# Start-up of the kernel: identity and first-norm gain merged into one loaded tile, tensor-engine warm-up matmuls, and a regrouped first gate projection

A Trainium2 kernel in Tile, reviewed for correctness before it was run.

## The reference

~~~python
import math
import jax
import jax.numpy as jnp
from jax import lax
import numpy as np
D_MODEL = 1024
BATCH = 1
SEQ = 256
DEPTH = 2
NORM_EPS = 1e-6
D_FF = 2816
CONV_CH = 1024
CONV_WIDTH = 31
SSM_D_INNER = 1024
SSM_HEAD_DIM = 64
SSM_HEADS = SSM_D_INNER // SSM_HEAD_DIM
SSM_GROUPS = 2
SSM_STATE = 128
SSM_CONV_WIDTH = 4
SSM_CHUNK = 128
SSM_XBC = SSM_D_INNER + 2 * SSM_GROUPS * SSM_STATE
HYB_IN_COLS = 2 * CONV_CH + SSM_D_INNER + SSM_XBC + SSM_HEADS
HYB_MIX_WIDTH = CONV_CH + SSM_D_INNER
ATTN_HEAD_DIM = 64
ATTN_HEADS = 8
DILATED_PATTERNS = ((128, 1), (512, 4), (2048, 16))
ATTN_GROUPS = len(DILATED_PATTERNS)
ATTN_BLOCK = 128
ATTN_QKV_COLS = 3 * ATTN_GROUPS * ATTN_HEADS * ATTN_HEAD_DIM
ATTN_OUT_WIDTH = ATTN_HEADS * ATTN_HEAD_DIM
N_EVEN = (DEPTH + 1) // 2
N_ODD = DEPTH // 2
kernel_name = 'hybrid_conv_ssd_dilated_attn_macaron'
def rms_norm(x, g):
    xf = x.astype(jnp.float32)
    y = xf * lax.rsqrt(jnp.mean(xf * xf, axis=-1, keepdims=True) + NORM_EPS)
    return (y * g.astype(jnp.float32)).astype(x.dtype)
def layer_norm(x, g, b):
    xf = x.astype(jnp.float32)
    xc = xf - jnp.mean(xf, axis=-1, keepdims=True)
    y = xc * lax.rsqrt(jnp.mean(xc * xc, axis=-1, keepdims=True) + NORM_EPS)
    return (y * g.astype(jnp.float32) + b.astype(jnp.float32)).astype(x.dtype)
def swiglu(u, w1, w2):
    gate, up = jnp.split(u @ w1, 2, axis=-1)
    return (jax.nn.silu(gate) * up) @ w2
def causal_depthwise_conv(x, w, b):
    k = w.shape[0]
    y = lax.conv_general_dilated(x, w[:, None, :].astype(x.dtype), window_strides=(1,), padding=[(k - 1, 0)], dimension_numbers=('NWC', 'WIO', 'NWC'), feature_group_count=x.shape[-1])
    return y + b.astype(x.dtype)
def conformer_conv(u, w_dw, b_dw, ln_g, ln_b):
    val, gate = jnp.split(u, 2, axis=-1)
    hid = causal_depthwise_conv(val * jax.nn.sigmoid(gate), w_dw, b_dw)
    return jax.nn.silu(layer_norm(hid, ln_g, ln_b))
def segsum(a):
    t = a.shape[-1]
    strict = jnp.tril(jnp.ones((t, t), dtype=bool), -1)
    incl = jnp.tril(jnp.ones((t, t), dtype=bool), 0)
    ss = jnp.cumsum(jnp.where(strict, a[..., :, None], 0.0), axis=-2)
    return jnp.where(incl, ss, -jnp.inf)
def ssd_chunked(x, a, bm, cm):
    bsz, seq, heads, hd = x.shape
    groups, nst = bm.shape[2], bm.shape[3]
    rep = heads // groups
    nc = seq // SSM_CHUNK
    x = x.reshape(bsz, nc, SSM_CHUNK, groups, rep, hd)
    a = a.reshape(bsz, nc, SSM_CHUNK, groups, rep).transpose(0, 3, 4, 1, 2)
    bm = bm.reshape(bsz, nc, SSM_CHUNK, groups, nst)
    cm = cm.reshape(bsz, nc, SSM_CHUNK, groups, nst)
    a_cum = jnp.cumsum(a, axis=-1)
    decay_in = jnp.exp(segsum(a))
    cb = jnp.einsum('bclgn,bcsgn->bgcls', cm, bm)
    y_diag = jnp.einsum('bgrcls,bcsgrp->bclgrp', cb[:, :, None] * decay_in, x)
    decay_states = jnp.exp(a_cum[..., -1:] - a_cum)
    states = jnp.einsum('bcsgn,bgrcs,bcsgrp->bcgrpn', bm, decay_states, x)
    states = jnp.concatenate([jnp.zeros_like(states[:, :1]), states], axis=1)
    chunk_tot = jnp.pad(a_cum[..., -1], ((0, 0), (0, 0), (0, 0), (1, 0)))
    decay_chunk = jnp.exp(segsum(chunk_tot))
    states = jnp.einsum('bgrzc,bcgrpn->bzgrpn', decay_chunk, states)[:, :-1]
    y_off = jnp.einsum('bclgn,bcgrpn,bgrcl->bclgrp', cm, states, jnp.exp(a_cum))
    return (y_diag + y_off).reshape(bsz, seq, heads, hd)
def mamba2_ssd(z, xbc, dt_raw, conv_w, conv_b, dt_bias, a_log, d_skip, norm_g):
    bsz, seq, _ = z.shape
    xbc = jax.nn.silu(causal_depthwise_conv(xbc, conv_w, conv_b)).astype(jnp.float32)
    xs, bm, cm = jnp.split(xbc, [SSM_D_INNER, SSM_D_INNER + SSM_GROUPS * SSM_STATE], axis=-1)
    xs = xs.reshape(bsz, seq, SSM_HEADS, SSM_HEAD_DIM)
    bm = bm.reshape(bsz, seq, SSM_GROUPS, SSM_STATE)
    cm = cm.reshape(bsz, seq, SSM_GROUPS, SSM_STATE)
    dt = jax.nn.softplus(dt_raw.astype(jnp.float32) + dt_bias.astype(jnp.float32))
    a = -jnp.exp(a_log.astype(jnp.float32))
    y = ssd_chunked(xs * dt[..., None], dt * a, bm, cm) + d_skip.astype(jnp.float32)[:, None] * xs
    y = y.reshape(bsz, seq, SSM_D_INNER) * jax.nn.silu(z.astype(jnp.float32))
    return rms_norm(y, norm_g).astype(z.dtype)
def conv_ssd_mixer(u, w_in, conv_dw_w, conv_dw_b, conv_ln_g, conv_ln_b, ssm_conv_w, ssm_conv_b, ssm_dt_bias, ssm_a_log, ssm_d, ssm_norm_g, w_out):
    proj = u @ w_in
    s0 = 2 * CONV_CH
    s1 = s0 + SSM_D_INNER
    s2 = s1 + SSM_XBC
    conv_in, z, xbc, dt_raw = jnp.split(proj, [s0, s1, s2], axis=-1)
    ya = conformer_conv(conv_in, conv_dw_w, conv_dw_b, conv_ln_g, conv_ln_b)
    yb = mamba2_ssd(z, xbc, dt_raw, ssm_conv_w, ssm_conv_b, ssm_dt_bias, ssm_a_log, ssm_d, ssm_norm_g)
    return jnp.concatenate([ya.astype(u.dtype), yb.astype(u.dtype)], axis=-1) @ w_out
def dilated_window_attention(q, k, v, slopes, window, dilation):
    bsz, seq, heads, dh = q.shape
    n = seq // dilation
    steps = window // dilation
    nb = -(-n // ATTN_BLOCK)
    pad = nb * ATTN_BLOCK - n
    def strided(t):
        t = t.reshape(bsz, n, dilation, heads, dh).transpose(0, 2, 1, 3, 4)
        t = t.reshape(bsz * dilation, n, heads, dh)
        t = jnp.pad(t, ((0, 0), (0, pad), (0, 0), (0, 0)))
        return t.reshape(bsz * dilation, nb, ATTN_BLOCK, heads, dh)
    def with_previous_block(t):
        prev = jnp.pad(t[:, :-1], ((0, 0), (1, 0), (0, 0), (0, 0), (0, 0)))
        return jnp.concatenate([prev, t], axis=2)
    qb = strided(q)
    kb = with_previous_block(strided(k))
    vb = with_previous_block(strided(v))
    scores = jnp.einsum('znqhd,znkhd->znhqk', qb.astype(jnp.float32), kb.astype(jnp.float32)) * (dh ** -0.5)
    qi = jnp.arange(ATTN_BLOCK)[:, None]
    kj = jnp.arange(2 * ATTN_BLOCK)[None, :] - ATTN_BLOCK
    rel = qi - kj
    blk0 = (jnp.arange(nb) * ATTN_BLOCK)[:, None, None]
    valid = (rel >= 0) & (rel <= steps) & (blk0 + kj >= 0)
    bias = -slopes[:, None, None] * (rel * dilation).astype(jnp.float32)
    scores = jnp.where(valid[None, :, None], scores + bias[None, None], -jnp.inf)
    lse = jax.nn.logsumexp(scores, axis=-1)
    probs = jnp.exp(scores - lse[..., None]).astype(v.dtype)
    out = jnp.einsum('znhqk,znkhd->znqhd', probs, vb)
    out = out.reshape(bsz, dilation, nb * ATTN_BLOCK, heads, dh)[:, :, :n]
    out = out.transpose(0, 2, 1, 3, 4).reshape(bsz, seq, heads, dh)
    lse = lse.transpose(0, 1, 3, 2).reshape(bsz, dilation, nb * ATTN_BLOCK, heads)[:, :, :n]
    lse = lse.transpose(0, 2, 1, 3).reshape(bsz, seq, heads)
    return out, lse
def dilated_attention_mixer(u, w_qkv, w_o):
    bsz, seq, _ = u.shape
    qkv = (u @ w_qkv).reshape(bsz, seq, 3, ATTN_GROUPS, ATTN_HEADS, ATTN_HEAD_DIM)
    slopes = jnp.exp2(-8.0 * jnp.arange(1, ATTN_HEADS + 1, dtype=jnp.float32) / ATTN_HEADS)
    outs = []
    lses = []
    for g, (window, dilation) in enumerate(DILATED_PATTERNS):
        o, l = dilated_window_attention(qkv[:, :, 0, g], qkv[:, :, 1, g], qkv[:, :, 2, g], slopes, window, dilation)
        outs.append(o)
        lses.append(l)
    weights = jax.nn.softmax(jnp.stack(lses, axis=0), axis=0)
    merged = jnp.einsum('gblh,gblhd->blhd', weights, jnp.stack(outs, axis=0).astype(jnp.float32))
    return merged.reshape(bsz, seq, ATTN_OUT_WIDTH).astype(u.dtype) @ w_o
def setup_inputs(seed: int = 0) -> dict:
    key = jax.random.key(seed)
    ks = jax.random.split(key, 20)
    def normal(k, shape, scale):
        return jax.random.normal(k, shape, jnp.float32) * scale
    x = normal(ks[0], (BATCH, SEQ, D_MODEL), 1.0)
    norm_g = 1.0 + normal(ks[1], (DEPTH, 6, D_MODEL), 0.05)
    ffn_w1 = normal(ks[2], (DEPTH, 2, D_MODEL, 2 * D_FF), D_MODEL ** -0.5)
    ffn_w2 = normal(ks[3], (DEPTH, 2, D_FF, D_MODEL), D_FF ** -0.5)
    hyb_w_in = normal(ks[4], (N_EVEN, D_MODEL, HYB_IN_COLS), D_MODEL ** -0.5)
    conv_dw_w = normal(ks[5], (N_EVEN, CONV_WIDTH, CONV_CH), CONV_WIDTH ** -0.5)
    conv_dw_b = normal(ks[6], (N_EVEN, CONV_CH), 0.02)
    conv_ln_g = 1.0 + normal(ks[7], (N_EVEN, CONV_CH), 0.05)
    conv_ln_b = normal(ks[8], (N_EVEN, CONV_CH), 0.02)
    ssm_conv_w = normal(ks[9], (N_EVEN, SSM_CONV_WIDTH, SSM_XBC), SSM_CONV_WIDTH ** -0.5)
    ssm_conv_b = normal(ks[10], (N_EVEN, SSM_XBC), 0.02)
    dt0 = jnp.exp(jax.random.uniform(ks[11], (N_EVEN, SSM_HEADS), jnp.float32, math.log(1e-3), math.log(1e-1)))
    ssm_dt_bias = dt0 + jnp.log(-jnp.expm1(-dt0))
    ssm_a_log = jnp.log(jax.random.uniform(ks[12], (N_EVEN, SSM_HEADS), jnp.float32, 1.0, 16.0))
    ssm_d = 1.0 + normal(ks[13], (N_EVEN, SSM_HEADS), 0.1)
    ssm_norm_g = 1.0 + normal(ks[14], (N_EVEN, SSM_D_INNER), 0.05)
    hyb_w_out = normal(ks[15], (N_EVEN, HYB_MIX_WIDTH, D_MODEL), HYB_MIX_WIDTH ** -0.5)
    attn_w_qkv = normal(ks[16], (N_ODD, D_MODEL, ATTN_QKV_COLS), D_MODEL ** -0.5)
    attn_w_o = normal(ks[17], (N_ODD, ATTN_OUT_WIDTH, D_MODEL), ATTN_OUT_WIDTH ** -0.5)
    return {'x': x, 'norm_g': norm_g, 'ffn_w1': ffn_w1, 'ffn_w2': ffn_w2, 'hyb_w_in': hyb_w_in, 'conv_dw_w': conv_dw_w, 'conv_dw_b': conv_dw_b, 'conv_ln_g': conv_ln_g, 'conv_ln_b': conv_ln_b, 'ssm_conv_w': ssm_conv_w, 'ssm_conv_b': ssm_conv_b, 'ssm_dt_bias': ssm_dt_bias, 'ssm_a_log': ssm_a_log, 'ssm_d': ssm_d, 'ssm_norm_g': ssm_norm_g, 'hyb_w_out': hyb_w_out, 'attn_w_qkv': attn_w_qkv, 'attn_w_o': attn_w_o}
def reference(x, norm_g, ffn_w1, ffn_w2, hyb_w_in, conv_dw_w, conv_dw_b, conv_ln_g, conv_ln_b, ssm_conv_w, ssm_conv_b, ssm_dt_bias, ssm_a_log, ssm_d, ssm_norm_g, hyb_w_out, attn_w_qkv, attn_w_o):
    h = x
    for i in range(DEPTH):
        g = norm_g[i]
        h = h + 0.5 * rms_norm(swiglu(rms_norm(h, g[0]), ffn_w1[i, 0], ffn_w2[i, 0]), g[1])
        u = rms_norm(h, g[2])
        j = i // 2
        if i % 2 == 0:
            m = conv_ssd_mixer(u, hyb_w_in[j], conv_dw_w[j], conv_dw_b[j], conv_ln_g[j], conv_ln_b[j], ssm_conv_w[j], ssm_conv_b[j], ssm_dt_bias[j], ssm_a_log[j], ssm_d[j], ssm_norm_g[j], hyb_w_out[j])
        else:
            m = dilated_attention_mixer(u, attn_w_qkv[j], attn_w_o[j])
        h = h + rms_norm(m, g[3])
        h = h + 0.5 * rms_norm(swiglu(rms_norm(h, g[4]), ffn_w1[i, 1], ffn_w2[i, 1]), g[5])
    return h
_drawn_inputs = setup_inputs
def setup_inputs(seed=0):
    import zlib
    import numpy as np
    out = dict(_drawn_inputs(seed))
    spreads = {}
    factors = {'conv_ln_b': 5.765, 'ssm_conv_b': 2.676}
    for name, (base, spread) in spreads.items():
        noise = np.random.default_rng([zlib.crc32(name.encode()), seed]).standard_normal(out[name].shape)
        drawn = base * np.exp(spread * noise) if base else spread * noise
        out[name] = jnp.asarray(drawn.astype(out[name].dtype))
    for name, factor in factors.items():
        out[name] = (out[name] * factor).astype(out[name].dtype)
    return out
~~~

## The kernel before

This version passed the check below.

Parts that the change does not touch are left out, as marked.

~~~python
from contextlib import ExitStack, contextmanager
import numpy as np
import concourse.bass as bass
import concourse.tile as tile
from concourse import mybir
from concourse._compat import with_exitstack
F32 = mybir.dt.float32
F32R = mybir.dt.float32r
BF16 = mybir.dt.bfloat16
AF = mybir.ActivationFunctionType
ALU = mybir.AluOpType
AX = mybir.AxisListType
PSUM = bass.MemoryType.PSUM
P = 128
D = 1024
DFF = 2816
SEQ = 256
NT = SEQ // P
KB = D // P
EPS = 1e-6
NCHUNK = DFF // 256
NEG = -1e30
DILATIONS = ((128, 1), (512, 4), (2048, 16))
RAW_BUFS = 4
W_BUFS = 4
AHEAD = 3
HURRY = 2000
LATE = 800
PIECE = 512
FIRST_PIECES = (512, 512)
FIRST_RANKS = (-1950, -1950)
SECOND = 30
POOL_PIECE = 512
ON_POOL = (1, 1, 1)
CONV = (2000,1600)
GATE = 200
CONV_INIT = (-500, -100)
GPSIMD_UNITS = range(38, 55)
SB_BUFS = {"s": 18, "v": 4, "cv": 5, "pt": 4, "sg": 4, "x": 4, "y0": 2, "y1": 2}
PS_BUFS = {"a": 4, "w": 2, "t": 1, "c": 1}
SMALL = {1: 16, 2: 12, 8: 28, 12: 2, 16: 6, 32: 8}
def _unit_a(cols512):
    a = cols512.reshape(KB, P, 512).transpose(1, 0, 2)
    return [a[:, 0:4].reshape(P, 2048), a[:, 4:8].reshape(P, 2048)]
def _unit_b(cols256):
    return [cols256.reshape(KB, P, 256).transpose(1, 0, 2).reshape(P, 2048)]
def _unit_k(rows256):
    return [rows256.reshape(2, P, D).transpose(1, 0, 2).reshape(P, 2048)]
def _ffn_units(w1, w2):
    def g(c):
        return w1[:, c * 256 : (c + 1) * 256]
    def u(c):
        return w1[:, DFF + c * 256 : DFF + (c + 1) * 256]
    def o(c):
        return _unit_k(w2[c * 256 : (c + 1) * 256])
    out = []
    for c in (0, 1):
        out += _unit_a(np.concatenate([g(c), u(c)], axis=1))
    for c in range(2, NCHUNK):
        out += _unit_b(g(c)) + _unit_b(u(c))
# ... lines 61 to 67 left out
def _hyb_units(w_in, w_out):
# ... lines 69 to 74 left out
    for j in (0, 1):
        out += _unit_a(np.concatenate([gate(j), val(j)], axis=1))
    for j in (2, 3):
        out += _unit_b(gate(j)) + _unit_b(val(j))
    for group, z in ((4, 5), None), ((0, 1), 0), ((2, 3), 1):
        for j in group:
            out += _unit_b(xbc[:, j * 256 : (j + 1) * 256])
        if z is not None:
            out += _unit_a(w_in[:, 2 * D + z * 512 : 2 * D + (z + 1) * 512])
    for j in (4, 5, 6, 7, 0, 1, 2, 3):
# ... lines 85 to 100 left out
def _weight_units(i):
# ... lines 102 to 108 left out
    return out
def _chan(a):
    k, c = a.shape
    return a.reshape(k, c // P, P).transpose(2, 1, 0).reshape(P, -1)
def _shape_consts():
    p = np.arange(P)
    ident = np.eye(P)
    after = (p[:, None] > p[None, :]) * 1.0
    upto = (p[:, None] <= p[None, :]) * 1.0
    tabs = []
    for window, dil in DILATIONS:
        for t in range(NT):
            q = p[:, None] + t * P
            k = np.arange((t + 1) * P)[None, :]
            ok = (q >= k) & (q - k <= window) & ((q - k) % dil == 0)
            tabs.append(np.where(ok, k - q, NEG))
    return np.concatenate([ident, after, upto] + tabs, axis=1).astype(np.float32)
C_ID, C_ORDER, C_TAB = 0, P, 3 * P
N_TAB = 3 * 3 * P
N_CONST = C_TAB + N_TAB
H_DW, H_DB, H_LG, H_LB, H_SW, H_SB = 0, 248, 256, 264, 272, 320
H_SG = 332
N_CHAN = 340
class View:
    def __init__(self, buf, ap, path=()):
        self.buf, self.ap, self.path = buf, ap, path
    def __getitem__(self, key):
# ... lines 136 to 141 left out
    def placed(self):
        ap = self.buf.tile()
# ... lines 144 to 146 left out
    def free_size(self):
        return int(np.prod([n for _, n in self.ap.ap][1:]))
    def pieces(self):
        dims = self.ap.ap[1:]
        at = np.array([self.ap.offset % self.buf.cols])
        for step, n in dims:
            at = (at[:, None] + step * np.arange(n if step else 1)).ravel()
        return np.unique(at // self.buf.grain).tolist()
LINE, LINES = 16, 512
class Buf:
    def __init__(self, kind, shape, dtype, index):
        self.kind, self.shape, self.dtype, self.index = kind, shape, dtype, index
        self.cols = int(np.prod(shape[1:]))
        self.grain = max(1, self.cols // 32)
        self.slot = self.real = None
# ... lines 162 to 164 left out
    def tile(self):
        if self.real is None:
            k = self.kind
            shape = [P, self.cols + k.margin] if k.margin else self.shape
            self.real = k.pool.tile(shape, self.dtype, name=f"{k.name}_{self.index}", tag=f"{k.name}{self.slot}", bufs=1)
        return self.real[:, self.shift : self.shift + self.cols] if self.kind.margin else self.real
class Kind:
    def __init__(self, pool, name, count, psum, margin):
        self.pool, self.name, self.count, self.psum, self.margin = pool, name, count, psum, margin
        self.bufs = []
# ... lines 175 to 177 left out
class Op:
    def __init__(self, index, engine, name, args, kw):
        self.index, self.engine, self.name, self.args, self.kw = index, engine, name, args, kw
        self.deps = {}
        self.bufs = []
        self.rank = index
class Engine:
    def __init__(self, rec, name):
        self.rec, self.name = rec, name
    def __getattr__(self, op):
        return lambda *args, **kw: self.rec.add(self.name, op, args, kw)
class Recorder:
    def __init__(self, tc):
        self.tc = tc
        self.ops = []
# ... lines 193 to 204 left out
    def like(self, shape, dtype):
        key = (*shape, dtype)
        if key not in self.shapes:
            self.shapes[key] = self.tc.nc.dram_tensor(f"like_{len(self.shapes)}", shape, dtype, kind="Internal").ap()
# ... lines 209 to 266 left out
    def schedule(self):
# ... lines 268 to 280 left out
        for o in ops:
            if not waits[o.index]:
                cands[o.engine].append(o)
        left = {}
# ... lines 285 to 315 left out
        while len(order) < len(ops):
# ... lines 317 to 341 left out
            if o.shares_port:
                length += max(0.0, free["gpsimd"] - s)
                held = s + length
            if e == "gpsimd":
                length += max(0.0, held - s)
            free[e] = s + length
# ... lines 348 to 354 left out
            for b in o.bufs:
                b.last = max(b.last, end[o.index])
                left[b] -= 1
                if not left[b]:
                    b.kind.free_at[b.slot] = b.last
                    stale = set(free)
            for u in users[o.index]:
                n = ops[u]
                ready[u] = max(ready[u], end[o.index] + latency(o, n, n.deps[o.index]))
                waits[u] -= 1
                if not waits[u]:
                    cands[n.engine].append(n)
                    stale.add(n.engine)
        return order
    def lay_out(self, order):
        first = {}
        for o in order:
            for b in o.bufs:
                if not b.kind.psum:
                    first.setdefault((b.kind.name, b.slot), b)
        size = lambda b: (b.cols + b.kind.margin) * mybir.dt.size(b.dtype)
        small = sorted((b for b in first.values() if size(b) % LINES and not b.kind.margin), key=size, reverse=True)
        for b in first.values():
            if size(b) % LINES == 0:
                b.tile()
        for b in first.values():
            if b.kind.margin:
                b.tile()
                room = -size(b) % LINES
                for other in list(small):
                    if (n := -(-size(other) // 32) * 32) <= room:
                        other.tile()
# ... lines 387 to 396 left out
RUN = 100000
SWITCH = 280.0
TABLE_LOAD = 1294.0
TABLE_RANKS = 200
GAP = 100.0
PAIRED = True
FIRST = 730.0
DMA_START = 1100.0
DMA_LATENCY = 900.0
LOOK = {"tensor": 50.0, "vector": 100.0, "scalar": 100.0, "gpsimd": 0.0, "sync": 0.0}
TABLES = {AF.Exp: "exp", AF.Silu: "silu", AF.Sigmoid: "sigmoid"}
def cost(op, out):
# ... lines 409 to 412 left out
    if op.engine == "tensor":
# ... lines 414 to 416 left out
        if stationary.ap.dtype == F32R:
            return n / 2.4 + 17.0 if n > 256 else 120.0, 0.0
        if PAIRED and (stationary.ap.ap[0][1] == 64 or stationary.free_size() == 64):
            return max(2 * n / 2.4 + 5.0, 110.0), 0.0
        return 2 * max(2 * n / 2.4 + 2.5, 112.0), 0.0
    psum = any(isinstance(a, View) and a.buf.kind.psum for a in (*op.args, *kw.values()))
    if op.engine == "scalar":
        op.table = TABLES.get(op.args[2])
        views = sum(isinstance(kw.get(k), View) for k in ("bias", "scale")) + ("accum_out" in kw)
        return 0.832 * n + (52.0 if psum else 96.0) + 93.0 * views, 0.0
    if op.engine == "gpsimd":
        if op.name == "memset":
            return 100.0, 0.0
        if n == 1:
            return 515.0, 0.0
        spread = any(isinstance(v, View) and v.ap.ap[-1][0] == 0 for v in kw.values())
        return (1.95 if spread else 2.35) * n + (10.0 if spread else 92.0), 0.0
    if op.engine == "vector":
        op.shares_port = not psum
        if op.name == "tensor_scalar" or op.name == "tensor_copy":
            return (0.52 if not psum else 1.04) * n + (70.0 if n < 64 else 130.0), 0.0
        if op.name == "scalar_tensor_tensor":
            return 1.03 * n + (130.0 if n > 64 and isinstance(kw.get("scalar"), View) else 75.0), 0.0
        if op.name == "bn_aggr":
            return 200.0, 0.0
        if op.name in ("tensor_reduce", "bn_stats"):
            n = op.kw["in_"].free_size()
        return 1.042 * n + 67.0, 0.0
    dst = kw["out"]
    cols = dst.free_size() if isinstance(dst, View) else kw["in_"].free_size()
    return 475.0, cols * P * 4 / 300.0
HANDOVER = {
    ("scalar", "vector"): 145.0,
    ("scalar", "gpsimd"): 190.0,
    ("scalar", "tensor"): 165.0,
    ("vector", "scalar"): 150.0,
    ("vector", "gpsimd"): 280.0,
    ("vector", "tensor"): 200.0,
    ("gpsimd", "vector"): 70.0,
    ("gpsimd", "scalar"): 80.0,
    ("tensor", "scalar"): 250.0,
    ("tensor", "vector"): 240.0,
}
def latency(a, b, read):
    if a.engine == b.engine:
        return (127.0 if a.engine == "vector" else 200.0 if a.engine == "scalar" else 0.0) if read else 0.0
    return HANDOVER.get((a.engine, b.engine), 150.0)
class Kernel:
    def __init__(self, ctx, tc, x, weights, w_dt, gains, chan, heads, dt_bias, consts, out):
        self.tc, self.nc = tc, Recorder(tc)
        self.weights, self.gains = weights, gains
        self.x, self.out = x, out
        self.n = 0
        self.next_unit = 0
        self.use_unit = 0
        self.units = {}
        self.bg = []
        nc = self.nc
        sb = ctx.enter_context(tc.tile_pool(name="sb", bufs=1))
        ps = ctx.enter_context(tc.tile_pool(name="ps", bufs=1, space=PSUM))
        kind = lambda name, count: nc.kind(sb, name, count, margin=LINE if name == "wh" else 0)
        kinds = {"raw": RAW_BUFS, "wh": W_BUFS, "wl": W_BUFS, "g": 2, "junk": 2}
        for name, count in {**kinds, **SB_BUFS, **{f"m{n}": count for n, count in SMALL.items()}}.items():
            kind(name, count)
        for name, count in PS_BUFS.items():
            nc.kind(ps, name, count, psum=True)
        self.kind = kind
        self.h = [self.keep(f"h{t}", [P, D]) for t in range(NT)]
        self.ident = self.keep("ident", [P, P])
        self.order = self.keep("order", [P, 2, P])
        self.consts = consts
        self.gain0 = self.keep("gain0", [P, KB])
        self.mhalf = self.keep("mhalf", [P, 1])
        nc.gpsimd.memset(self.mhalf, -0.5)
        self.mean = self.keep("mean", [P, P])
        nc.gpsimd.memset(self.mean, 1.0 / D)
        self.chan = self.keep("chan", [P, N_CHAN])
        self.heads = self.keep("heads", [P, 2, 16])
        self.dt_bias = self.keep("dtb", [16, 1])
        self.in_small = (chan, heads, dt_bias, w_dt)
    def keep(self, name, shape, dtype=F32):
        self.kind(name, 1)
        return self.nc.tile(name, shape, dtype)
    def slot(self, shape, dtype=F32, tag="s"):
        return self.nc.tile(tag, shape, dtype)
    def sm(self, cols):
        return self.nc.tile(f"m{cols}", [P, cols])
    def ps(self, shape, tag="w"):
        return self.nc.tile(tag, shape)
    def acc_tile(self):
        return [self.ps([P, 512], "a") for _ in range(2)]
    def gain(self, i):
        g = self.slot([P, D], tag="g")
        self.nc.sync.dma_start(out=g, in_=self.gains[i : i + 1, :].partition_broadcast(P).rearrange("p a d -> p (a d)"))
        return g
    def split(self, hi, lo, src, engine=None):
        self.nc.scalar.activation(hi, src, AF.Copy)
        (engine or self.nc.vector).tensor_tensor(out=lo, in0=src, in1=hi.bitcast(F32), op=ALU.subtract)
    def prefetch(self, upto):
        while self.next_unit < min(upto, self.weights.shape[0]):
            i = self.next_unit
            raw = self.slot([P, 2048], tag="raw")
            step = FIRST_PIECES[i] if i < len(FIRST_PIECES) else 2048
            for c in range(0, 2048, step):
                self.nc.sync.dma_start(out=raw[:, c : c + step], in_=self.weights[i][:, c : c + step])
            hi = self.slot([P, 2048], F32R, "wh")
            lo = self.slot([P, 2048], F32R, "wl")
            with self.nc.moved(FIRST_RANKS[i] if i < len(FIRST_PIECES) else LATE):
                engine, step = (self.nc.gpsimd, POOL_PIECE) if i == 1 or i in GPSIMD_UNITS else (self.nc.vector, PIECE)
                if i < len(FIRST_PIECES):
                    step = FIRST_PIECES[i]
                for c in range(0, 2048, step):
                    self.split(*(a[:, c : c + step] for a in (hi, lo, raw)), engine)
            self.units[i] = (hi, lo)
            self.next_unit += 1
    def unit(self, inner):
        i = self.use_unit
        self.use_unit += 1
        self.prefetch(i + 1 + AHEAD)
        hi, lo = self.units.pop(i)
        hi.buf.shift = LINE if inner == 256 else 0
        r = lambda a: a.rearrange("p (k n) -> p k n", n=inner)
        return r(hi), r(lo)
    def mm3(self, out, a, b, start, stop, **kw):
        mm = self.nc.tensor.matmul
        mm(out, a[0], b[0], start=start, stop=False, **kw)
        mm(out, a[0], b[1], start=False, stop=False, **kw)
        mm(out, a[1], b[0], start=False, stop=stop, **kw)
    def transposed_tile(self):
        return [self.slot([P, 2, 2, SEQ], F32R, "x") for _ in range(KB // 2)]
    def xa(self, xT, t, kb):
        return tuple(xT[kb // 2][:, kb % 2, p, t * P : (t + 1) * P] for p in range(2))
    def xb(self, xT, kb):
        return tuple(xT[kb // 2][:, kb % 2, p, :] for p in range(2))
    def x_out(self, xT, t):
        return tuple(lambda j, p=p: xT[j][:, :, p, t * P : (t + 1) * P] for p in range(2))
    def tok_major(self, ps_half, xT, t, units, blocks=range(KB)):
        for kb in blocks:
            hi, lo = units[kb // 4]
            k = kb % 4
            self.mm3(ps_half, self.xa(xT, t, kb), (hi[:, k, :], lo[:, k, :]), kb == 0, kb == KB - 1)
    def feat_major(self, ps, xT, unit, blk):
        hi, lo = unit
        for kb in range(KB):
            w = tuple(a[:, kb, blk * P : (blk + 1) * P] for a in (hi, lo))
            x = self.xb(xT, kb)
            mm = self.nc.tensor.matmul
            mm(ps, w[0], x[0], start=kb == 0, stop=False)
            mm(ps, w[0], x[1], start=False, stop=False)
            mm(ps, w[1], x[0], start=False, stop=kb == KB - 1)
    def by_parts(self, xT, unit, blk, bank, out, scale=1.0):
        nc = self.nc
        hi, lo = unit
        ps = self.ps([P, 2, SEQ], bank)
        for kb in range(KB):
            w = tuple(a[:, kb, blk * P : (blk + 1) * P] for a in (hi, lo))
            x = xT[kb // 2][:, kb % 2]
            nc.tensor.matmul(ps, w[0], x, start=kb == 0, stop=False)
            nc.tensor.matmul(ps[:, 0, :], w[1], x[:, 0, :], start=False, stop=kb == KB - 1)
        nc.scalar.activation(out, ps[:, 1, :], AF.Copy, scale=scale)
        if scale == 1.0:
            nc.vector.tensor_tensor(out=out, in0=ps[:, 0, :], in1=out, op=ALU.add)
        else:
            nc.vector.scalar_tensor_tensor(out=out, in0=ps[:, 0, :], scalar=scale, in1=out, op0=ALU.mult, op1=ALU.add)
    def acc_pairs(self, acc, lhs, unit, kk, start, stop, halves=(0, 1), **kw):
        hi, lo = unit
        for hf in halves:
            c = slice(hf * 512, (hf + 1) * 512)
            self.mm3(acc[hf], lhs, (hi[:, kk, c], lo[:, kk, c]), start, stop, **kw)
    def to_transposed(self, src, hi_of, lo_of, n, banks="tc", gain=None, later=0):
        nc = self.nc
        for q in range(n // 4):
            ps = self.ps([P, 4, P], banks[q])
            with nc.moved(q * later):
                for k in range(4):
                    nc.tensor.transpose(ps[:, k, :], src[q][:, k * P : (k + 1) * P], self.ident)
                if gain is not None:
                    scale = lambda k: gain[:, 4 * q + k : 4 * q + k + 1]
                    for k in range(4):
                        nc.scalar.activation(hi_of(2 * q + k // 2)[:, k % 2, :], ps[:, k, :], AF.Copy, scale=scale(k))
                    for k in range(4):
                        hi, lo = (f(2 * q + k // 2)[:, k % 2, :] for f in (hi_of, lo_of))
                        nc.vector.scalar_tensor_tensor(out=lo, in0=ps[:, k, :], scalar=scale(k), in1=hi.bitcast(F32), op0=ALU.mult, op1=ALU.subtract)
                    continue
            for j in range(2):
# ... lines 602 to 604 left out
    def rstd(self, sums, eps):
# ... lines 606 to 608 left out
        r = self.sm(1)
        nc.gpsimd.tensor_tensor(out=r, in0=v, in1=self.mhalf, op=ALU.pow)
        return r
    def sumsq(self, acc, src, scale):
        junk = self.slot([P, 512], BF16, "junk")
        self.nc.scalar.activation(junk, src, AF.Square, scale=scale, accum_out=acc)
    def post_pre(self, t, y, half, gpost, gpre, xT, last=False):
        with self.nc.moved(-HURRY):
            self._post_pre(t, y, half, gpost, gpre, xT, last)
    def _post_pre(self, t, y, half, gpost, gpre, xT, last):
        nc = self.nc
        f = 2.0 if half else 1.0
        h = self.h[t]
        hs = [slice(hf * 512, (hf + 1) * 512) for hf in range(2)]
        yg = [self.slot([P, 512], tag=f"y{t}") for _ in range(2)]
        if y is not None:
            ss = self.sm(2)
            for hf in range(2):
                self.sumsq(ss[:, hf : hf + 1], y[hf], f / 32.0)
                if hf == 1:
                    r = self.rstd(ss, f * f * EPS)
                nc.vector.tensor_tensor(out=yg[hf], in0=y[hf], in1=gpost[:, hs[hf]], op=ALU.mult)
        s2 = self.sm(2) if gpre is not None else None
        for hf in range(2):
            if y is not None:
                nc.vector.scalar_tensor_tensor(out=h[:, hs[hf]], in0=yg[hf], scalar=r, in1=h[:, hs[hf]], op0=ALU.mult, op1=ALU.add)
            if last:
                nc.sync.dma_start(out=self.out[t * P : (t + 1) * P, hs[hf]], in_=h[:, hs[hf]])
            if gpre is not None:
                self.sumsq(s2[:, hf : hf + 1], h[:, hs[hf]], 1 / 32.0)
                if y is not None:
                    nc.vector.tensor_tensor(out=yg[hf], in0=h[:, hs[hf]], in1=gpre[:, hs[hf]], op=ALU.mult)
        if gpre is None:
            return
        r2 = self.rstd(s2, EPS)
        for hf in range(2):
            nc.vector.tensor_scalar(yg[hf], yg[hf] if y is not None else h[:, hs[hf]], r2, None, ALU.mult)
        self.to_transposed(yg, *self.x_out(xT, t), KB, gain=gpre if y is None else None, later=0 if y is not None else SECOND)
    def gated_tok(self, xT, func, consume, bank="tt", first=False):
        nc = self.nc
        units = [[self.unit(512), self.unit(512)] for _ in range(2)]
        prods = {}
        def product(t, c):
            ps = self.ps([P, 512])
            self.tok_major(ps, xT, t, units[c])
            prods[t, c] = self.gate_mul(ps, func)
        if first:
            ps = [self.ps([P, 512]) for _ in range(NT)]
            for part in range(2):
                for t in range(NT):
                    self.tok_major(ps[t], xT, t, units[0], range(part * 4, part * 4 + 4))
            for t in range(NT):
                prods[t, 0] = self.gate_mul(ps[t], func)
        else:
            product(0, 0)
        product(0, 1)
        for c in range(2):
            if (1, c) not in prods:
                product(1, c)
            pt = self.ps([P, NT, 2, P], bank[c])
            for t in range(NT):
                for b in range(2):
                    nc.tensor.transpose(pt[:, t, b, :], prods[t, c][:, b * P : (b + 1) * P], self.ident)
            consume(c, pt.rearrange("p t b n -> p b t n"))
    def gate_mul(self, ps, func, out=None):
        if out is None:
            out = self.slot([P, 256], tag="pt")
        sg = self.slot([P, 256], tag="sg")
        self.nc.scalar.activation(sg, ps[:, 0:256], func)
        self.nc.vector.tensor_tensor(out=out, in0=sg, in1=ps[:, 256:512], op=ALU.mult)
        return out
    def gated_feat(self, xT, func, parts=None):
        first, second = self.unit(256), self.unit(256)
        out = self.slot([P, 2, SEQ], tag="cv")
        for b in range(2):
            if parts:
                sg, up = (self.slot([P, SEQ], tag="sg") for _ in range(2))
                self.by_parts(xT, first, b, parts[b][0], sg)
                self.nc.scalar.activation(sg, sg, func)
                self.by_parts(xT, second, b, parts[b][1], up)
                self.nc.vector.tensor_tensor(out=out[:, b, :], in0=sg, in1=up, op=ALU.mult)
                continue
            ps = self.ps([P, 512])
            self.feat_major(ps[:, 0:256], xT, first, b)
            self.feat_major(ps[:, 256:512], xT, second, b)
            self.gate_mul(ps, func, out[:, b, :])
        return out
    def ffn(self, xT, done):
# ... lines 697 to 701 left out
        def consume(c, src):
            hi, lo = hid_tile(c)
            nc.scalar.activation(hi, src, AF.Copy)
            nc.vector.tensor_tensor(out=lo, in0=src, in1=hi.bitcast(F32), op=ALU.subtract)
        self.gated_tok(xT, AF.Silu, consume, first=self.use_unit == 0)
        acc = [None, None]
        def down(c, t, unit, halves=(0, 1)):
            if acc[t] is None:
                acc[t] = self.acc_tile()
            for b in range(2):
                self.acc_pairs(acc[t], (hid[c][0][:, t, b, :], hid[c][1][:, t, b, :]), unit, b, c == 0 and b == 0, c == NCHUNK - 1 and b == 1, halves)
        for c in range(2, NCHUNK):
            if c == NCHUNK - 2 and self.use_unit < 40:
                self.load_small()
            pr = self.gated_feat(xT, AF.Silu, parts=("ww", "tc"))
            hi, lo = hid_tile(c)
            self.split(hi, lo, pr.rearrange("p b (t n) -> p b t n", t=NT))
            ready = [0, 1] if c == 2 else [c - 1] if c <= NCHUNK - 3 else []
            for d in ready:
# ... lines 721 to 729 left out
    def step_sizes(self, xT):
        nc = self.nc
        pd, pt = self.ps([P, SEQ]), self.ps([P, NT * 16])
        o = pd[0:16, 0:SEQ]
        for kb in range(KB):
            xh, xl = self.xb(xT, kb)
            wh, wl = (a[:, kb, :] for a in self.wdt)
            nc.tensor.matmul(o, wh, xh, start=kb == 0, stop=False)
            nc.tensor.matmul(o, wh, xl, start=False, stop=False)
            nc.tensor.matmul(o, wl, xh, start=False, stop=kb == KB - 1)
        dtr = self.slot([16, SEQ], tag="pt")
        nc.vector.tensor_scalar(dtr, pd[0:16, 0:SEQ], self.dt_bias[:, 0:1], None, ALU.add)
        for t in range(NT):
            nc.tensor.transpose(pt[:, 16 * t : 16 * t + 16], dtr[:, t * P : (t + 1) * P], self.ident[0:16, 0:16])
        N = NT * 16
        V, A = nc.vector, nc.scalar
# ... lines 746 to 752 left out
        ea = self.sm(16)
        A.activation(ea, self.heads[:, 0, :], AF.Exp)
        V.tensor_scalar(num, e, 2.0, None, ALU.add)
        V.reciprocal(out=num, in_=num)
# ... lines 757 to 766 left out
    def hybrid(self, xT, done):
        nc = self.nc
        V = nc.vector
        XD, XK, YZ = (nc.gpsimd if x else V for x in ON_POOL)
        chan = self.chan
        glu = []
        def consume(c, src):
# ... lines 774 to 780 left out
        def long_conv():
            out = []
            for j0 in (0, 2):
                acc = [self.ps([P, 2, SEQ], tag) for tag in "tc"]
                part = lambda i: (acc[i % 2][:, i // 2, :], glu[j0 + i % 2][:, i // 2, :], 2 * (j0 + i % 2) + i // 2)
                tap = lambda ct, shift: chan[:, H_DW + ct * 31 + 30 - shift : H_DW + ct * 31 + 31 - shift]
                with nc.moved(CONV_INIT[j0 // 2]):
# ... lines 788 to 883 left out
        stats = [self.sm(12) for _ in range(NT)]
        def ln_half(half, banks):
            for t in range(NT):
                ps = self.ps([P, 512], banks[t])
# ... lines 888 to 988 left out
    def attention(self, xT, done):
        nc = self.nc
        V = nc.vector
# ... lines 992 to 995 left out
        def values(g, then=None):
# ... lines 997 to 1007 left out
            return out
        def proj(scale, banks):
            tiles = []
            for _ in range(2):
# ... lines 1012 to 1017 left out
        def softmax(g, qT, kT):
# ... lines 1019 to 1033 left out
            for t in range(NT):
# ... lines 1035 to 1040 left out
                for i in range(4 // per):
                    for r in range(2):
                        s = self.slot([P, per, nk])
                        for j in range(per):
                            hd = 2 * (i * per + j) + r
                            V.scalar_tensor_tensor(out=s[:, j, :], in0=tab, scalar=2.0 ** -(hd + 1), in1=banks[t, i, r][:, j, :], op0=ALU.mult, op1=ALU.add)
                        V.tensor_reduce(out=mxv[:, i * per : (i + 1) * per, r], in_=s, axis=AX.X, op=ALU.max)
                        tiles.append(s)
                if g:
# ... lines 1050 to 1059 left out
        def settle(t):
            per = 4 // (t + 1)
            den = sums[t][2]
            for g in range(2):
# ... lines 1064 to 1066 left out
                fv = f.rearrange("p (b r) -> p b r", r=2)
                for n, s in enumerate(probs[t][g]):
                    i, r = n // 2, n % 2
                    nc.gpsimd.tensor_tensor(out=s, in0=s, in1=fv[:, i * per : (i + 1) * per, r].unsqueeze(2).to_broadcast([P, per, (t + 1) * P]), op=ALU.mult)
                part, both = self.sm(8), self.sm(8)
                V.tensor_tensor(out=part, in0=sums[t][g], in1=f, op=ALU.mult)
                V.tensor_tensor(out=both, in0=part, in1=den, op=ALU.add)
                den = both
            r = self.sm(8)
            V.reciprocal(out=r, in_=den)
            return r
        def spread(t, r):
# ... lines 1079 to 1082 left out
            for b in range(4):
                nc.tensor.transpose(ps[:, b, :], wide[:, b * P : (b + 1) * P], self.ident)
            out = self.slot([P, 4, P], tag=f"y{t}")
            nc.scalar.activation(out, ps, AF.Copy)
            return out
        def turned(g, t):
# ... lines 1089 to 1092 left out
            for i in range(2 * nb):
                ps = self.ps([P, 4, P], ("tcww" if g == 1 and t else "tctc")[i])
                for j in range(4):
                    hd, kb = divmod(i * 4 + j, nb)
                    s = tiles[(hd // 2) // per * 2 + hd % 2]
                    nc.tensor.transpose(ps[:, j, :], s[:, (hd // 2) % per, kb * P : (kb + 1) * P], self.ident)
                o = self.slot([P, 4, P], tag="sg" if (g, t) == (1, 0) else "cv")
                if i == 1:
# ... lines 1101 to 1105 left out
        def weigh(g, t, v, pT):
# ... lines 1107 to 1109 left out
            with nc.together():
                for kb in range(nb):
                    for hd in range(8):
                        n = hd * nb + kb
                        out = po[t][(hd % 2) * 64 : (hd % 2) * 64 + 64, hd // 2, :]
                        nc.tensor.matmul(out, v[kb][:, hd * 64 : (hd + 1) * 64], pT[n // 4][:, n % 4, :], start=g == 2 and kb == 0 and hd < 2, stop=g == 1 and kb == nb - 1 and hd >= 6)
        first_q = []
        def queries(t):
# ... lines 1118 to 1120 left out
            ps = self.ps([P, 512])
            self.tok_major(ps, xT, t, unit)
            s = self.slot([P, 512])
            nc.scalar.activation(s, ps, AF.Copy, scale=0.125)
            pt = self.ps([P, 4, P], "tc"[t])
            for b in range(4):
                nc.tensor.transpose(pt[:, b, :], s[:, b * P : (b + 1) * P], self.ident)
            for i in range(2):
                V.tensor_copy(out=tiles[i][:, :, t * P : (t + 1) * P], in_=pt[:, 2 * i : 2 * i + 2, :])
# ... lines 1130 to 1141 left out
                rden = [spread(t, rden[t]) for t in range(NT)]
        oT = [tuple(self.slot([P, NT, 2, P], F32R) for _ in range(2)) for _ in range(2)]
        units = [self.unit(D) for _ in range(2)]
        for t in range(NT):
            o = self.slot([P, 4, P])
            V.tensor_tensor(out=o, in0=po[t], in1=rden[t], op=ALU.mult)
            for j in range(2):
                self.split(oT[j][0][:, t], oT[j][1][:, t], o[:, 2 * j : 2 * j + 2, :])
            acc = self.acc_tile()
            for hf, j in ((hf, j) for hf in range(2) for j in range(2)):
                for b in range(2):
                    self.acc_pairs(acc, (oT[j][0][:, t, b, :], oT[j][1][:, t, b, :]), units[j], b, j == 0 and b == 0, j == 1 and b == 1, (hf,))
            done(t, acc)
    def run(self):
        stages = [
            (self.ffn, True),
            (self.hybrid, False),
            (self.ffn, True),
            (self.ffn, True),
            (self.attention, False),
            (self.ffn, True),
        ]
        xT = self.transposed_tile()
        load = self.nc.sync.dma_start
        for hf in range(2):
            c = slice(hf * 512, (hf + 1) * 512)
            load(out=self.h[0][:, c], in_=self.x[0:P, c])
        load(out=self.ident, in_=self.consts[:, C_ID : C_ID + P])
        load(out=self.gain0, in_=self.in_small[0][:, N_CHAN : N_CHAN + KB])
        for hf in range(2):
            c = slice(hf * 512, (hf + 1) * 512)
            load(out=self.h[1][:, c], in_=self.x[P : 2 * P, c])
        self.prefetch(2)
        for t in range(NT):
            self.post_pre(t, None, False, None, self.gain0, xT)
        for i, (stage, half) in enumerate(stages):
            box = {}
            def done(t, y):
                last = i == len(stages) - 1
                if t == 0:
                    box["post"] = self.gain(2 * i + 1)
                    box["pre"] = None if last else self.gain(2 * i + 2)
                    box["x"] = None if last else self.transposed_tile()
                self.post_pre(t, y, half, box["post"], box["pre"], box["x"], last=last)
            stage(xT, done)
            xT = box["x"]
        self.nc.issue()
@with_exitstack
def tile_hybrid_blocks(ctx: ExitStack, tc: tile.TileContext, *args):
    Kernel(ctx, tc, *args).run()
def kernel(**inputs):
    import concourse.bacc as bacc
    from concourse.bass_utils import run_bass_kernel_spmd
    i = {k: np.asarray(v) for k, v in inputs.items()}
    units = np.stack(_weight_units(i))
    arrays = {
        "x": i["x"].reshape(SEQ, D),
        "weights": units,
        "w_dt": i["hyb_w_in"][0][:, 4608:].reshape(KB, P, 16).transpose(1, 0, 2),
        "gains": i["norm_g"].reshape(12, D),
        "chan": np.concatenate(
            [
                _chan(i["conv_dw_w"][0]),
                _chan(i["conv_dw_b"]),
                _chan(i["conv_ln_g"]),
                _chan(i["conv_ln_b"]),
                _chan(i["ssm_conv_w"][0]),
                _chan(i["ssm_conv_b"]),
                _chan(i["ssm_norm_g"]),
                _chan(i["norm_g"][0, 0:1]),
            ],
            axis=1,
        ),
        "heads": np.concatenate([i["ssm_a_log"], i["ssm_d"]], axis=0),
        "dt_bias": i["ssm_dt_bias"].reshape(16, 1),
        "consts": _shape_consts(),
    }
    nc = bacc.Bacc("TRN2", target_bir_lowering=False, num_devices=1)
    feed, args = {}, []
    for name, a in arrays.items():
        feed[f"in_{name}"] = np.ascontiguousarray(a)
        args.append(nc.dram_tensor(f"in_{name}", a.shape, F32, kind="ExternalInput").ap())
    args.append(nc.dram_tensor("out_0", (SEQ, D), F32, kind="ExternalOutput").ap())
    with tile.TileContext(nc) as tc:
        tile_hybrid_blocks(tc, *args)
    r = run_bass_kernel_spmd(nc, [feed], core_ids=[0])
    return r.results[0]["out_0"].reshape(1, SEQ, D)
~~~

## The change

The change shortens the start of the kernel. The identity matrix and the first norm's gain arrive as one packed DRAM input with a single DMA, and twelve dummy matmuls on a tile of ones raise the tensor engine's clock while the inputs load. The first gate projection is reordered so that, for each token tile, all products with a weight unit's high part run before those with its low part. The second token tile's opening transposes move to the otherwise idle "a" banks.

~~~diff
--- before.py
+++ after.py
@@ -27,10 +27,11 @@
 HURRY = 2000
 LATE = 800
 PIECE = 512
 FIRST_PIECES = (512, 512)
-FIRST_RANKS = (-1950, -1950)
+FIRST_RANKS = (-1940, -1940)
 SECOND = 30
+WARM = 12
 POOL_PIECE = 512
 ON_POOL = (1, 1, 1)
 CONV = (2000,1600)
 GATE = 200
@@ -461,9 +462,9 @@
     if a.engine == b.engine:
         return (127.0 if a.engine == "vector" else 200.0 if a.engine == "scalar" else 0.0) if read else 0.0
     return HANDOVER.get((a.engine, b.engine), 150.0)
 class Kernel:
-    def __init__(self, ctx, tc, x, weights, w_dt, gains, chan, heads, dt_bias, consts, out):
+    def __init__(self, ctx, tc, x, weights, w_dt, gains, chan, heads, dt_bias, consts, first, out):
         self.tc, self.nc = tc, Recorder(tc)
         self.weights, self.gains = weights, gains
         self.x, self.out = x, out
         self.n = 0
@@ -481,16 +482,19 @@
         for name, count in PS_BUFS.items():
             nc.kind(ps, name, count, psum=True)
         self.kind = kind
         self.h = [self.keep(f"h{t}", [P, D]) for t in range(NT)]
-        self.ident = self.keep("ident", [P, P])
+        first = self.first_in = self.keep("first", [P, P + KB])
+        self.ident, self.gain0 = first[:, 0:P], first[:, P : P + KB]
         self.order = self.keep("order", [P, 2, P])
-        self.consts = consts
-        self.gain0 = self.keep("gain0", [P, KB])
+        self.consts, self.first = consts, first
+        warm = self.keep("warm", [P, P])
+        nc.gpsimd.memset(warm, 1.0)
+        ps = self.ps([P, 512], "a")
+        for i in range(WARM):
+            nc.tensor.matmul(ps[:, 0:P], warm, warm, start=True, stop=True)
         self.mhalf = self.keep("mhalf", [P, 1])
         nc.gpsimd.memset(self.mhalf, -0.5)
-        self.mean = self.keep("mean", [P, P])
-        nc.gpsimd.memset(self.mean, 1.0 / D)
         self.chan = self.keep("chan", [P, N_CHAN])
         self.heads = self.keep("heads", [P, 2, 16])
         self.dt_bias = self.keep("dtb", [16, 1])
         self.in_small = (chan, heads, dt_bias, w_dt)
@@ -554,8 +558,14 @@
         for kb in blocks:
             hi, lo = units[kb // 4]
             k = kb % 4
             self.mm3(ps_half, self.xa(xT, t, kb), (hi[:, k, :], lo[:, k, :]), kb == 0, kb == KB - 1)
+    def by_weights(self, ps, xT, t, unit, part):
+        hi, lo = unit
+        x = [self.xa(xT, t, 4 * part + k) for k in range(4)]
+        pairs = [(x[k][p], hi[:, k, :]) for k in range(4) for p in range(2)] + [(x[k][0], lo[:, k, :]) for k in range(4)]
+        for i, (a, b) in enumerate(pairs):
+            self.nc.tensor.matmul(ps, a, b, start=not part and not i, stop=part == 1 and i == 11)
     def feat_major(self, ps, xT, unit, blk):
         hi, lo = unit
         for kb in range(KB):
             w = tuple(a[:, kb, blk * P : (blk + 1) * P] for a in (hi, lo))
@@ -642,9 +652,9 @@
             return
         r2 = self.rstd(s2, EPS)
         for hf in range(2):
             nc.vector.tensor_scalar(yg[hf], yg[hf] if y is not None else h[:, hs[hf]], r2, None, ALU.mult)
-        self.to_transposed(yg, *self.x_out(xT, t), KB, gain=gpre if y is None else None, later=0 if y is not None else SECOND)
+        self.to_transposed(yg, *self.x_out(xT, t), KB, banks="aa" if y is None and t else "tc", gain=gpre if y is None else None, later=0 if y is not None else SECOND)
     def gated_tok(self, xT, func, consume, bank="tt", first=False):
         nc = self.nc
         units = [[self.unit(512), self.unit(512)] for _ in range(2)]
         prods = {}
@@ -655,9 +665,9 @@
         if first:
             ps = [self.ps([P, 512]) for _ in range(NT)]
             for part in range(2):
                 for t in range(NT):
-                    self.tok_major(ps[t], xT, t, units[0], range(part * 4, part * 4 + 4))
+                    self.by_weights(ps[t], xT, t, units[0][part], part)
             for t in range(NT):
                 prods[t, 0] = self.gate_mul(ps[t], func)
         else:
             product(0, 0)
@@ -1165,10 +1175,9 @@
         load = self.nc.sync.dma_start
         for hf in range(2):
             c = slice(hf * 512, (hf + 1) * 512)
             load(out=self.h[0][:, c], in_=self.x[0:P, c])
-        load(out=self.ident, in_=self.consts[:, C_ID : C_ID + P])
-        load(out=self.gain0, in_=self.in_small[0][:, N_CHAN : N_CHAN + KB])
+        load(out=self.first_in, in_=self.first)
         for hf in range(2):
             c = slice(hf * 512, (hf + 1) * 512)
             load(out=self.h[1][:, c], in_=self.x[P : 2 * P, c])
         self.prefetch(2)
@@ -1207,15 +1216,15 @@
                 _chan(i["conv_ln_b"]),
                 _chan(i["ssm_conv_w"][0]),
                 _chan(i["ssm_conv_b"]),
                 _chan(i["ssm_norm_g"]),
-                _chan(i["norm_g"][0, 0:1]),
             ],
             axis=1,
         ),
         "heads": np.concatenate([i["ssm_a_log"], i["ssm_d"]], axis=0),
         "dt_bias": i["ssm_dt_bias"].reshape(16, 1),
         "consts": _shape_consts(),
+        "first": np.concatenate([_shape_consts()[:, C_ID : C_ID + P], _chan(i["norm_g"][0, 0:1])], axis=1),
     }
     nc = bacc.Bacc("TRN2", target_bir_lowering=False, num_devices=1)
     feed, args = {}, []
     for name, a in arrays.items():
~~~

## The check

The check is the build for the chip, then a run in the instruction-level simulator with its race detector on. The run must end, and the outputs must be finite and agree with the reference within bounds. The ways it can end:

A. it passes
B. a data race: two accesses to the same memory (SBUF, PSUM or DRAM) that nothing orders, a PSUM bank conflict among them
C. a semaphore race: a wait that different increments can meet, or an increment or clear that is not ordered with a wait and can change what the wait sees
D. deadlock or hang: instructions wait on each other for ever, whether the build finds the cycle, the simulator stops, or the run times out
E. NaN or inf turns up in an output or on the way
F. wrong values: finite, but they differ from the reference by more than the check allows
G. a read of memory that was never written or still holds another tile's data, or an access out of bounds
H. the build refuses the kernel: no space, an operand or instruction that the hardware rules do not allow, or a check of the builder such as low-precision accumulation
I. the chip stops the program with an error

## The review, before the run

**Least trusted place: the `first` tile and its load.** `__init__` takes a new parameter `first`, the DRAM AP of `in_first`. Its body then runs `first = self.first_in = self.keep("first", [P, P + KB])`, which rebinds the local name to an SBUF view.

Three lines later, `self.consts, self.first = consts, first` stores that view. The DRAM AP is no longer reachable by any name the kernel uses. The argument order in `arrays` is correct, so the caller does not cause this and does not repair it.

In `run`, `load(out=self.first_in, in_=self.first)` therefore has the same [128, 136] SBUF tile as source and destination. Nothing writes that tile beforehand: there is no memset and no other DMA. The old loads of `ident` from `self.consts` and of `gain0` from `in_small[0]` are deleted.

Shapes and dtypes of the two sides match exactly, so no shape check objects. In-place operands are ordinary here (`V.reciprocal(out=num, in_=num)`), so a self-dependency in the recorder is unlikely.

The DMA reads 136 never-written fp32 columns per partition, which the simulator holds as NaN. If the read itself were tolerated, the NaN would pass into `self.ident` and `self.gain0`. The first `nc.tensor.transpose(..., self.ident)` and the `scale=scale(k)` activations would read it. No later write repairs the tile.

**Warm-up matmuls.** `warm` is memset by gpsimd before the matmuls read it, and that dependency is tracked. All twelve use `start=True, stop=True` on `ps[:, 0:P]`, so each overwrites and none adds to stale PSUM. Nothing reads the result. Safe.

**PSUM banks.** Kinds a, w, t and c hold 4+2+1+1 = 8 banks. The warm-up takes one "a" tile. Token tile 1's opening transposes take two more through `banks="aa"`. The down-projection accumulators come later and reuse slots through tracked releases. The "w" pair still holds the two `ps[t]` groups. Safe.

**`by_weights`.** Each part issues 8 products with hi (x hi and x lo for k = 0..3) and 4 with lo, which is 12. Over both parts that makes 24, the same three-term set as `mm3` over eight blocks. `start` is true only at part 0, i = 0, and `stop` only at part 1, i = 11. Both token tiles have their own bank, so one group's start does not clear the other's written bits, which the Trainium skill's PSUM page says happens over a whole bank. `units[0][part]` matches the old `units[kb // 4]`. Only the summation order changes. Safe.

**Layout of `first`.** It has 544 bytes per partition, no longer a multiple of 512, so it joins the small buffers. The room beside a `wh` tile is 448 bytes, so it goes elsewhere. Removing `ident`, `gain0` and `mean` frees 1056 bytes, while `first` and `warm` need 1056. Space should hold, apart from padding.

**Removed names.** No code shown reads `self.mean`; a use in an omitted part would raise at build. `chan` shrinks to 340 columns, equal to `N_CHAN`, and the shown read beyond that is gone. `consts` still carries the order matrices and tables.

**Ordering.** Reads of `ident` and `gain0` follow the DMA through views of the same buffer. The order is sound; the contents are not. `FIRST_RANKS` changes only scheduling priority.

The fault is certain from the code. What remains open is whether it is reported as a read of unwritten memory, as a later NaN, or as a builder refusal.

Chances: A 0.02, B 0.02, C 0.01, D 0.02, E 0.28, F 0.01, G 0.58, H 0.05, I 0.01.

Forecast: G

## The result

The version read memory that it had not written, or went out of bounds.

~~~text
RuntimeError: Attempt to read data for sbuf tensor first_0_167 (id: 101) accessed memory that's uninitialized
~~~

## The repair

A later version passed the same check. Against the failing version:

~~~diff
--- before.py
+++ after.py
@@ -477,20 +477,20 @@
         ps = ctx.enter_context(tc.tile_pool(name="ps", bufs=1, space=PSUM))
         kind = lambda name, count: nc.kind(sb, name, count, margin=LINE if name == "wh" else 0)
         kinds = {"raw": RAW_BUFS, "wh": W_BUFS, "wl": W_BUFS, "g": 2, "junk": 2}
         for name, count in {**kinds, **SB_BUFS, **{f"m{n}": count for n, count in SMALL.items()}}.items():
             kind(name, count)
         for name, count in PS_BUFS.items():
             nc.kind(ps, name, count, psum=True)
         self.kind = kind
         self.h = [self.keep(f"h{t}", [P, D]) for t in range(NT)]
-        first = self.first_in = self.keep("first", [P, P + KB])
-        self.ident, self.gain0 = first[:, 0:P], first[:, P : P + KB]
+        start = self.start_in = self.keep("start", [P, P + KB])
+        self.ident, self.gain0 = start[:, 0:P], start[:, P : P + KB]
         self.order = self.keep("order", [P, 2, P])
         self.consts, self.first = consts, first
         warm = self.keep("warm", [P, P])
         nc.gpsimd.memset(warm, 1.0)
         ps = self.ps([P, 512], "a")
         for i in range(WARM):
             nc.tensor.matmul(ps[:, 0:P], warm, warm, start=True, stop=True)
         self.mhalf = self.keep("mhalf", [P, 1])
         nc.gpsimd.memset(self.mhalf, -0.5)
@@ -1170,19 +1170,19 @@
             (self.ffn, True),
             (self.attention, False),
             (self.ffn, True),
         ]
         xT = self.transposed_tile()
         load = self.nc.sync.dma_start
         for hf in range(2):
             c = slice(hf * 512, (hf + 1) * 512)
             load(out=self.h[0][:, c], in_=self.x[0:P, c])
-        load(out=self.first_in, in_=self.first)
+        load(out=self.start_in, in_=self.first)
         for hf in range(2):
             c = slice(hf * 512, (hf + 1) * 512)
             load(out=self.h[1][:, c], in_=self.x[P : 2 * P, c])
         self.prefetch(2)
         for t in range(NT):
             self.post_pre(t, None, False, None, self.gain0, xT)
         for i, (stage, half) in enumerate(stages):
             box = {}
             def done(t, y):
~~~

## Why

**The fault.** `__init__` gained a parameter `first`, the DRAM access pattern of `in_first`. The body then uses the same name for an SBUF tile: `first = self.first_in = self.keep("first", [P, P + KB])`. From that line on, the local `first` is the SBUF view.

Two lines below the slices of `ident` and `gain0` comes `self.consts, self.first = consts, first`. It was meant to keep the DRAM input, but it keeps the SBUF view. `self.first` and `self.first_in` are now the same tile.

In `run`, `load(out=self.first_in, in_=self.first)` is therefore a DMA from the tile onto itself. The shapes agree, both [128, 136], and both sides are F32, so nothing in the build refused it. The host still fills `in_first`, but no instruction reads it.

**How the message arises.** The change also deletes the two old loads, into `self.ident` and into `self.gain0`, so this DMA is the only writer of the tile. It is also the tile's first reader in code order. The transposes that take `self.ident` and the activations that take `self.gain0` as scale are recorded later, from `post_pre` on, and depend on it.

The source has never been written. The simulator stops with "Attempt to read data for sbuf tensor first_0_167 (id: 101) accessed memory that's uninitialized". The name fits `name=f"{k.name}_{self.index}"` for kind `first`, index 0. An SBUF tensor is named, not the DRAM input.

**The repair.** `start = self.start_in = self.keep("start", [P, P + KB])` gives the tile a name of its own, so the parameter `first` survives. The unchanged line `self.consts, self.first = consts, first` then stores the DRAM pattern.

The slices `start[:, 0:P]` and `start[:, P : P + KB]`, and `load(out=self.start_in, in_=self.first)`, follow the rename. The DMA now runs from DRAM into SBUF and fills all 136 columns that `ident` and `gain0` cover.

This is a cure, since the missing data now arrives. It is not a memset that would only quiet the checker. What matters is the new local name. The new attribute name `start_in` and the tag string "start" only keep the names consistent.

The rest of the change is untouched by the repair: the warm-up matmuls, `by_weights`, the "aa" banks, the new `FIRST_RANKS` and the removal of `mean`. The later version passed with all of it, so none of it fails this check.

**Not settled.** The message does not name the reading instruction. That it was the self-copy follows from the code order and dependencies. What the outputs would have been had the read been allowed was not run.

## On a chip

Yes, by the code. The packed input would never be loaded, so the identity and the first norm's gain would be whatever those SBUF bytes held before, and every transpose through `self.ident` would go wrong unless those bytes happened to hold the identity, most likely with no error raised. This rests on the code; no chip run is shown.

## The review in hindsight

The review was right in cause and letter. The deciding step was following one name through `__init__`: it noted that the body "rebinds the local name to an SBUF view", and that `self.first` is assigned only afterwards. It then checked that no memset or other DMA writes the tile, which turned a naming slip into a certain unwritten read.

It also weighed why the build would not object, from equal shapes and dtypes and from in-place operands elsewhere in the kernel. That kept the refusal at 0.05. The remaining doubt was mainly between the read being reported at once and NaN turning up later. It gave the first 0.58, where the simulator's refusal took effect. The parts it called safe, such as the twelve products per call of `by_weights` and the PSUM banks, are carried unchanged into the version that passed.

## What to carry to other kernels

When a change adds a parameter, look for a later assignment to the same name in the body, and check what each use after that line refers to. For every load, resolve both operands to their memory: a DMA whose source and destination are the same tile can pass shape and dtype checks and brings in nothing. When separate loads are merged into one, confirm that the new load really reads the input, since it may have become the only writer of everything sliced from that tile, as here.
